# A change to a kernel

A Trainium2 kernel in raw Bass. Each change is traced through the code before it is run; then its result is given, and at the end why.

## The inputs

From the reference program:

~~~python
D_MODEL = 1024
BATCH = 1
SEQ = 512
DEPTH = 2
N_EVEN = (DEPTH + 1) // 2
N_ODD = DEPTH // 2
HG_HEADS = 4
HG_DK = 128
HG_DV = 128
HG_WIDTH = HG_HEADS * HG_DK
HG_CHUNK = 32
CV_CH = D_MODEL - HG_HEADS * HG_DV
CV_K = 31
IN_COLS = 4 * HG_WIDTH + 2 * CV_CH
POOL_WINDOWS = (2, 4, 8, 16)
POOL_GROUPS = len(POOL_WINDOWS)
POOL_CH = D_MODEL // POOL_GROUPS
MEM_LEN = 256
XA_HEADS = 4
XA_DH = D_MODEL // XA_HEADS
D_FF = -(-(8 * D_MODEL) // (3 * 256)) * 256
ALPHA = (2 * DEPTH) ** 0.25
BETA = (8 * DEPTH) ** -0.25
LN_EPS = 1e-5
RMS_EPS = 1e-6
N_A_LAYERS = DEPTH // 2
N_B_LAYERS = DEPTH - N_A_LAYERS
GLA_HEADS = 4
GLA_KEY_DIM = D_MODEL // 2
GLA_VAL_DIM = D_MODEL
GLA_HK = GLA_KEY_DIM // GLA_HEADS
GLA_HV = GLA_VAL_DIM // GLA_HEADS
GLA_GATE_RANK = 16
GLA_GATE_NORM = 16.0
GLA_CHUNK = 64
A_PROJ = 2 * GLA_KEY_DIM + 2 * GLA_VAL_DIM + GLA_GATE_RANK
SWA_HEAD_DIM = 64
SWA_Q_HEADS = D_MODEL // SWA_HEAD_DIM
SWA_GROUP = 8
SWA_KV_HEADS = SWA_Q_HEADS // SWA_GROUP
def setup_inputs(seed=0):
    out = dict(first_inputs(seed))
    for name, value in second_inputs(seed + 1).items():
        if name != "x":
            out[name + "_2"] = value
    return out
def setup_inputs(seed=0):
    import zlib
    import numpy as np
    out = dict(_drawn_inputs(seed))
    spreads = {}
    factors = {'lb_param': 4.502,
     'mem_ln_g': 8.0,
     'mem_ln_b': 3.469,
     'hg_norm_g': 8.0,
     'cv_b': 5.804,
     'cv_ln_g': 8.0,
     'cv_ln_b': 8.0,
     'pool_scale': 6.3,
     'a_onorm_2': 4.872,
     'kv_norm_2': 8.0,
     'b_sinks_2': 35.172,
     'ln_mlp_2': 3.784,
     'ln_final_2': 7.449}
    for name, (base, spread) in spreads.items():
        noise = np.random.default_rng([zlib.crc32(name.encode()), seed]).standard_normal(out[name].shape)
        drawn = base * np.exp(spread * noise) if base else spread * noise
        out[name] = __import__('jax').numpy.asarray(drawn.astype(out[name].dtype))
    for name, factor in factors.items():
        out[name] = (out[name] * factor).astype(out[name].dtype)
    return out
~~~

## The kernel

This version passes the check below. Parts that the changes do not touch are left out, as marked.

~~~python
import math
from contextlib import ExitStack
import numpy as np
import concourse.bass as bass
from concourse import mybir
F32 = mybir.dt.float32
F32R = mybir.dt.float32r
U32 = mybir.dt.uint32
ACT = mybir.ActivationFunctionType
ALU = mybir.AluOpType
AX = mybir.AxisListType
D, T, P = 1024, 512, 128
KT = D // P
TT = T // P
MEM = 256
MT = MEM // P
UNIT = 2048
# ... lines 18 to 31 left out
UNITS = {}
N_UNITS = 0
for _name, _n in STAGES:
    UNITS[_name] = N_UNITS
# ... lines 36 to 83 left out
FILL = {}
def plan_banks():
    used, full = [0] * 8, [0] * 8
    def fill(key, bank, unit=None):
        FILL[key] = (bank, used[bank], 0, unit, full[bank] + 1, 0)
        used[bank] += 1
        full[bank] += unit is None
    def loop(trips, units_per_trip, fills):
# ... lines 92 to 94 left out
        for key, b, unit in fills:
            FILL[key] = (b, u[b], per[b], unit, v[b] + 1, per_full[b] if unit is None else units_per_trip)
            u[b] += 1
            v[b] += unit is None
        for b in range(8):
            used[b] += trips * per[b]
            full[b] += trips * per_full[b]
# ... lines 102 to 104 left out
        fill((stage, j, 1), 2 * (n % 2) + 1, n)
    def pairs(stage, n):
        for j in range(n):
            pair(stage, j)
# ... lines 109 to 115 stand in the diff
        fill((name, "sq"), 7)
    def gla():
        for h in range(HEADS + 1):
            if h < HEADS:
# ... lines 120 to 127 left out
            for t in range(TT):
# ... lines 129 to 155 left out
        def step(h):
            if h < HEADS:
                fill((name, "s", h, 0), 4)
                fill((name, "s", h, 1), 5)
            if h >= 2:
                for d in range(2):
                    fill((name, "o", h - 2, d), 2 * (h % 2) + d)
            if 1 <= h <= HEADS:
                fill((name, "pT", h - 1, 0), 6)
                fill((name, "pT", h - 1, 1), 7)
# ... lines 166 to 205 left out
    norm("memn")
    pairs("g", 2), pairs("a1", 1), pairs("q", 2), token_pair("v", 0, TT)
    linear_attention("hg", HG_FILLER)
    norm("cvn")
    for l in range(2):
        if l == 0:
            pairs("mixo", 4)
# ... lines 213 to 219 stand in the diff
            pool_values(0)
            for g in range(4):
                if g < 3:
                    pool_values(g + 1)
                pool_means(g)
        norm(f"mixn{l}")
        if l == 0:
            pairs(FILLER["mixn0"], 2)
        else:
            token_pair(FILLER["mixn1"], 0, MT)
# ... lines 230 to 270 left out
FILLER = {"mixn0": "mk1a", "xan0": "mk1b", "ffnn0": "mv1a", "mixn1": "mv1b"}
SUMMED = 2
# ... lines 273 to 281 left out
class Tally:
    def __init__(self, eng, sem):
        self.eng, self.sem, self.n, self.i, self.per = eng, sem, 0, None, 0
    def step(self, ins):
        ins.then_inc(self.sem, 1)
        self.n += 1
        return self.n
    def wait(self, n=None):
        self.eng.wait_ge(self.sem, at(self.i, self.per, self.n if n is None else n))
# ... lines 291 to 296 left out
class Seen:
    def __init__(self, eng, sems):
        self.eng, self.sems, self.n = eng, sems, {}
    def next(self, name, k=1):
        self.n[name] = self.n.get(name, 0) + k
        self.eng.wait_ge(self.sems[name], self.n[name])
    def skip(self, name, k):
        self.n[name] = self.n.get(name, 0) + k
# ... lines 305 to 331 left out
def build(nc, x, mem, params, consts, table, w_gk2, sinks, w, out):
    scratch = nc.dram_tensor("rel_scratch", [16, 384], F32, kind="Internal").ap()
    with ExitStack() as ctx:
        def sb(stack, name, shape, dt=F32):
            return stack.enter_context(nc.sbuf_tensor(name, shape, dt))
        def new_sem(name):
            return ctx.enter_context(nc.semaphore(name))
# ... lines 339 to 351 left out
        act_steps, dve_steps, out_stored = new_sem("act_steps"), new_sem("dve_steps"), new_sem("out_stored")
# ... lines 353 to 355 left out
        ones = sb(ctx, "ones", [P, P])
# ... lines 357 to 374 left out
        xs = sb(ctx, "xs", [P, KT, T])
# ... lines 376 to 380 left out
        sum_x = sb(ctx, "sum_x", [P, T])
        sum_q = sb(ctx, "sum_q", [P, T])
        sq = sb(ctx, "sq", [P, 2, T])
        mean = sb(ctx, "mean", [P, T])
        rstd = sb(ctx, "rstd", [P, T])
# ... lines 386 to 404 left out
        keys, values = [mk, mk1], [mv, mv1]
# ... lines 406 to 457 left out
        def bank(key):
            return banks[FILL[key][0]]
        def wait_full(eng, key, i=None):
            b, _, _, unit, n, per = FILL[key]
            if unit is None:
                eng.wait_ge(bank_full[b], at(i, per, n))
            else:
                eng.wait_ge(unit_used, at(i, per, unit + 1))
        def wait_free(eng, key, i=None):
            b, n, per = FILL[key][:3]
            if n:
                eng.wait_ge(bank_free[b], at(i, per, n))
        def wait_drained(eng, key, i=None):
            b, n, per = FILL[key][:3]
            eng.wait_ge(bank_free[b], at(i, per, n + 1))
        def free(ins, key):
            ins.then_inc(bank_free[FILL[key][0]], 1)
# ... lines 475 to 478 left out
        def pair_keys(stage, n=4):
            return [(stage, j, m) for j in range(n) for m in range(2)]
        def last_down_keys(name):
            return [(name, "last", "d", m) for m in range(KT)]
# ... lines 483 to 486 left out
        def _(sp):
            def load(s, n):
                sp.dma_start(w_raw[:, s, :], w[n, :, :]).then_inc(raw_loaded[s], 16)
            sp.dma_start(xs[:, 0:2, :], x[:, 0:2, :]).then_inc(x_loaded[0], 16)
            half = UNIT // 2
            sp.dma_start(w_raw[:, 0, 0:half], w[0, :, 0:half]).then_inc(first_half_loaded, 16)
            sp.dma_start(xs[:, 2:4, :], x[:, 2:4, :]).then_inc(x_loaded[1], 16)
            sp.dma_start(w_raw[:, 0, half:], w[0, :, half:]).then_inc(raw_loaded[0], 16)
            for c in range(2, 4):
                sp.dma_start(xs[:, 2 * c:2 * c + 2, :], x[:, 2 * c:2 * c + 2, :]).then_inc(x_loaded[c], 16)
# ... lines 497 to 502 left out
            for k in range(KT):
                sp.wait_ge(sem["out_ready"], k + 1)
                sp.dma_start(out[:, k, :], xs[:, k, :]).then_inc(out_stored, 16)
            sp.wait_ge(out_stored, 16 * KT)
        @block.gpsimd
        def _(pool):
# ... lines 509 to 511 left out
            pool.memset(ones[:, :], 1.0).then_inc(ones_ready, 1)
# ... lines 513 to 542 left out
        def _(pe):
            seen = Seen(pe, sem)
            def mm(dst, a, b, start, stop):
                return pe.matmul(dst, a, b, start=start, stop=stop)
# ... lines 547 to 550 left out
            def full(ins, key):
                b, _, _, unit, _, _ = FILL[key]
                ins.then_inc(bank_full[b] if unit is None else unit_used, 1)
# ... lines 554 to 559 left out
            def feature_unit(stage, j, src=xtile, n=T, ready=None):
# ... lines 561 to 565 left out
                for k in range(KT):
                    if ready:
                        ready(k)
                    for m in range(2):
                        last = mm3(bank((stage, j, m))[:, 0:n], weights(c, k * 256 + m * P, P), src(k), k == 0, k == KT - 1)
                        if k == KT - 1:
                            full(last, (stage, j, m))
            def token_half(stage, p, half, src, tiles):
                c = UNITS[stage] + 2 * p + half
                pe.wait_ge(w_lo_ready, c + 1)
                for t in range(tiles):
                    key = (stage, p, t)
                    if half == 0:
                        wait_free(pe, key)
                    for k in range(KT // 2):
                        h, l = src(KT // 2 * half + k)
                        last = mm3(bank(key)[:, :], (h[:, t * P:(t + 1) * P], l[:, t * P:(t + 1) * P]),
                                   weights(c, k * T, T), half == 0 and k == 0, half == 1 and k == KT // 2 - 1)
                    if half == 1:
# ... lines 585 to 590 stand in the diff
                    wait_free(pe, mean_)
                    for k in range(tiles - SUMMED):
                        wait_tile(k)
                        mm(bank(mean_)[:, :], ones[:, :], x_at(k), k == 0, False)
                seen.next("sq_used", tiles - SUMMED - 1)
                if not all_tiles:
                    wait_free(pe, mean_)
                    mm(bank(mean_)[:, :], ones[:, :], sum_x[:, :], True, False)
                wait_free(pe, sq_)
                mm(bank(sq_)[:, :], ones[:, :], sum_q[:, :], True, False)
                for k in range(tiles - SUMMED, tiles):
# ... lines 602 to 606 left out
                seen.skip("sq_ready", tiles - SUMMED)
# ... lines 608 to 611 left out
            def xs_at(k):
                return xs[:, k, :]
            def residual_norm(name, keys_, all_tiles=False):
                layer_norm_sums(name, xs_at, lambda k: wait_drained(pe, keys_[k]), all_tiles=all_tiles)
            def rms_norm_sums(name):
                key = (name, "sq")
                seen.next("sq_used", KT - SUMMED - 1)
                wait_free(pe, key)
                mm(bank(key)[:, :], ones[:, :], sum_q[:, :], True, False)
                squares_of_last(key)
# ... lines 622 to 629 left out
            def linear_attention(name, chunk, q, k, states, kend, kpad, v_at, dv, filler):
# ... lines 631 to 633 left out
                def unit(j):
# ... lines 635 to 730 left out
            def cross_attention(l):
                name = f"xa{l}"
                def step(h):
                    if h < HEADS:
                        wait_drained(pe, (f"xq{l}", h, 1))
                        for g in range(2):
                            key = (name, "s", h, g)
                            wait_free(pe, key)
                            for t in range(2):
                                for d in range(2):
                                    f = 2 * h + d
                                    last = mm(bank(key)[:, t * MEM:(t + 1) * MEM],
                                              qf[:, f, (2 * g + t) * P:(2 * g + t + 1) * P], keys[l][:, f, :], d == 0, d == 1)
                            full(last, key)
                    if h >= 2:
                        g = h - 2
                        if l == 1 and g == 0:
                            wait_drained(pe, ("mv1b", 0, 1))
                        if h >= HEADS:
                            out_tiles(l, range(2 * (h - HEADS), 2 * (h - HEADS) + 2))
                        for mt in range(MT):
                            wait_drained(pe, (name, "pT", g, mt))
                        for d in range(2):
                            key = (name, "o", g, d)
                            wait_free(pe, key)
                            for mt in range(MT):
                                v = mt * D + g * 2 * P + d * P
                                last = mm(bank(key)[:, :], values[l][:, v:v + P], pT[:, g % 2, mt, :], mt == 0, mt == 1)
                            full(last, key)
                    if 1 <= h <= HEADS:
                        g = h - 1
                        seen.next("p_ready")
                        for mt in range(MT):
                            key = (name, "pT", g, mt)
                            wait_free(pe, key)
                            for t in range(TT):
                                last = pe.transpose(bank(key)[:, t * P:(t + 1) * P],
                                                    pr[:, g % 2, t, mt * P:(mt + 1) * P], ident[:, :])
                            full(last, key)
                return step
            def chunks(name, ready):
                U, base, gate = UNITS[name], chunk_base[name], gated[name]
# ... lines 773 to 865 left out
            def pool_values(g):
# ... lines 867 to 869 left out
                for half in range(2):
                    wait_free(pe, ("pool", "z", g, half))
# ... lines 872 to 882 left out
            def pool_means(g):
                for half in range(2):
                    wait_drained(pe, ("pool", "z", g, half))
                for m in range(2):
                    key = ("pool", 0, 2 * g + m)
                    wait_free(pe, key)
                    for t in range(TT):
                        last = mm(bank(key)[:, t * P:(t + 1) * P], zt[:, g, t, m * P:(m + 1) * P],
                                  window[:, 1 if t == 0 else 0, g, 0:P], True, t == 0)
                        if t:
                            last = mm(bank(key)[:, t * P:t * P + BAND - P], zt[:, g, t - 1, m * P:(m + 1) * P],
                                      window[:, 0, g, P:BAND], False, True)
                    full(last, key)
            for l in range(2):
                filler(FILLER[f"mixn{l}"])
# ... lines 898 to 900 left out
                for j in range(1, 4):
                    feature_unit(f"xo{l}", j)
                residual_norm(f"xan{l}", pair_keys(f"xo{l}"))
# ... lines 904 to 910 stand in the diff
                    pe.wait_ge(window_loaded, 16)
                    for g in range(4):
# ... lines 913 to 919 stand in the diff
            def first_queries(k):
                if k == 0:
                    pe.wait_ge(w_lo_ready, c + 2)
                    for m in range(2):
                        wait_free(pe, ("gq", 0, m))
                for m in range(2):
                    last = mm3(bank(("gq", 0, m))[:, :], weights(c + 1, k * 256 + m * P, P), xtile(k), k == 0, k == KT - 1)
                    if k == KT - 1:
                        full(last, ("gq", 0, m))
# ... lines 929 to 961 left out
            def tile_and_sums(name):
                def ready(k):
                    tile_ready(k)
                    if k == 2:
                        rms_norm_sums(name)
# ... lines 967 to 970 left out
            def bias_tile(m):
                wait_free(pe, ("bias", m))
                full(mm(bank(("bias", m))[:, :], flip[:, :], sf[:, m * T:(m + 1) * T], True, True), ("bias", m))
# ... lines 974 to 980 stand in the diff
            feature_unit("sk", 0, ytile, ready=kv_ready)
            for m in range(2, 8):
                bias_tile(m)
# ... lines 984 to 988 left out
            full(last, ("sv", 0, 0))
            qv = sf[:, :].rearrange("p (k t) -> p k t", k=KT)
            def swa(it):
# ... lines 992 to 995 left out
                if it < SWA_ITEMS:
                    hp, nn = it // 2, it % 2
                    if nn == 0:
                        wait_drained(pe, ("sq", hp // 2, hp % 2))
                    keys_ = [("swa", "s", it, j) for j in range(2)]
                    for j in range(2):
                        wait_free(pe, keys_[j])
# ... lines 1003 to 1013 left out
                    half_unit("sq", 1 + it // 4, it // 2 % 2, range(4 * (it % 2), 4 * (it % 2) + 4), xtile)
# ... lines 1015 to 1061 left out
            feature_unit("sq", 0, ready=tile_ready)
            wait_drained(pe, ("sv", 0, 0))
            wait_free(pe, ("svT", 0))
            for t in range(TT):
                a = slice(t * P, (t + 1) * P)
                last = pe.transpose(bank(("svT", 0))[:, a], vf[:, a], ident[:, :])
            full(last, ("svT", 0))
            for it in range(SWA_ITEMS + 2):
                swa(it)
            half_unit("so", 0, 1, range(0, 7), ytile)
            half_unit("so", 0, 0, range(7, 8), ytile, head_ready)
            half_unit("so", 0, 1, range(7, 8), ytile)
# ... lines 1074 to 1080 stand in the diff
            steps = Tally(act, act_steps)
            def give(ins, name):
                ins.then_inc(sem[name], 1)
            def split_hi(c, i=None, per=0):
                if c >= N_UNITS:
                    return
                act.wait_ge(raw_loaded[c % 2], at(i, 8 * per, 16 * (c // 2 + 1)))
                if c >= 2:
                    act.wait_ge(unit_used, at(i, per, c - 1))
                act.activation(w_hi[:, c % 2, :], w_raw[:, c % 2, :], ACT.Copy).then_inc(w_hi_ready, 1)
            def drain(key, dst, src, func=ACT.Copy, i=None, **kw):
                wait_full(act, key, i)
                free(act.activation(dst, src, func, **kw), key)
            def drain_pair(stage, j, dst, n=T, func=ACT.Copy, **kw):
                for m in range(2):
                    drain((stage, j, m), dst(m), bank((stage, j, m))[:, 0:n], func, **kw)
            def high(k, src, scale=None, dst=None):
                kw = {} if scale is None else {"scale": scale}
                give(act.activation((xh if dst is None else dst)[:, k, :], src, ACT.Copy, **kw), "x_hi")
            def square(k, src):
                if k == 2 or k >= 4:
                    seen.next("sq_used")
                give(act.activation(sq[:, k % 2, :], src, ACT.Square), "sq_ready")
            def inverse_root(dst, name):
                steps.step(act.activation(dst, dst, ACT.Ln))
                steps.wait()
                give(act.activation(dst, dst, ACT.Exp, scale=-0.5), name)
            def mean_stats(name, n, count=T, split=None):
                if split:
# ... lines 1110 to 1117 stand in the diff
                wait_drained(act, (name, "sq"))
                inverse_root(rstd[:, :], "rstd_ready")
            def apply_norm(param, l, then, n, stage=None, between=None):
                def copy_out(j):
                    if stage[:2] == "mk":
                        f = 4 * "ab".index(stage[3]) + 2 * j
                        drain_pair(stage, j, lambda m: mk1[:, f + m, :], MEM)
                    else:
                        f = 512 * "ab".index(stage[3])
                        for t in range(MT * j):
                            drain((stage, 0, t), mv1[:, t * D + f:t * D + f + T], bank((stage, 0, t))[:, :])
                for k in range(KT):
                    if stage is None:
                        if k == 4 and n is not None:
# ... lines 1132 to 1140 stand in the diff
                    then(k)
            def behind(name):
                if name == "ffnn1":
                    return UNITS["gq"]
                return UNITS[FILLER[name]] + 1 if name in FILLER else None
# ... lines 1146 to 1149 left out
            def high_of_xs(k):
                own_xn()
                high(k, xs[:, k, :])
            def residual(keys, c0, n_units, norm, n=D, first=0, gain=None):
                for j in range(n_units):
                    if j >= first:
                        split_hi(c0 + j + 1)
                    for m in range(2):
                        k = 2 * j + m
                        wait_drained(act, keys[k])
# ... lines 1160 to 1170 left out
            def chunks(name, final_squares=True):
                U, base, gate = UNITS[name], chunk_base[name], gated[name]
# ... lines 1173 to 1192 left out
                def down(c, i=None):
                    split_hi(c + 1, i, per)
# ... lines 1195 to 1200 left out
                    down(c + 2 * k_ + 1, i)
                c += trips * per
                if not gate:
                    up("late", c, 2 * trips + 1)
# ... lines 1205 to 1210 stand in the diff
            def linear_attention(name, chunk, b_, eb, kend, kpad, scale, dv, out_tile, filler, last_values, before_last=None):
                def prepare(h):
                    if h == 0:
                        seen.next("b_ready", HEADS)
# ... lines 1215 to 1217 left out
                    give(act.activation(eb[:, :], b_[:, h, :], ACT.Exp, scale=scale), "eb_ready")
                    give(act.activation(kend[:, :], b_[:, h, :], ACT.Exp, scale=-scale), "eb_ready")
                def unit(j):
# ... lines 1221 to 1283 left out
                def step(h):
                    if h >= 2:
                        key = (name, "pT", h - 2, 0)
                        drain(key, pT[:, h % 2, 0, :], bank(key)[:, :])
                    if h < HEADS:
                        seen.next("rowmax_ready")
                        for t in range(TT):
                            key = (name, "s", h, t // 2)
                            last = act.activation(pr[:, h % 2, t, :], bank(key)[:, (t % 2) * MEM:(t % 2 + 1) * MEM], ACT.Exp,
                                                  bias=rmax[:, h % 2, t:t + 1], accum_out=rsum[:, h % 2, t:t + 1])
                            if t % 2:
                                free(last, key)
                    if h >= 2:
                        for d in range(2):
                            key = (name, "o", h - 2, d)
                            wait_full(act, key)
                            high(2 * (h - 2) + d, bank(key)[:, :])
# ... lines 1301 to 1304 left out
            for half in range(2):
                a = slice(half * UNIT // 2, (half + 1) * UNIT // 2)
                act.wait_ge(raw_loaded[0] if half else first_half_loaded, 16)
                act.activation(w_hi[:, 0, a], w_raw[:, 0, a], ACT.Copy).then_inc(w_hi_ready if half else sem["first_hi"], 1)
# ... lines 1309 to 1315 left out
            U = UNITS["ag0"]
# ... lines 1317 to 1346 left out
            steps.wait()
# ... lines 1348 to 1352 left out
            def values_out():
                for t in range(TT):
                    drain(("v", 0, t), hv[:, t, :], bank(("v", 0, t))[:, :])
            split_hi(UNITS["v"] + 1)
            split_hi(UNITS["v"] + 2)
# ... lines 1358 to 1361 left out
            linear_attention("hg", 32, hb, heb, henb, kend_hg, 1.0, 1, lambda h, d: hq[:, h, :], HG_FILLER,
                             values_out, conv_squares)
            mean_stats("cvn", 512)
            for k in range(4):
                seen.next("zn_ready")
# ... lines 1367 to 1375 stand in the diff
                queries_ahead(lambda j: j and split_hi(UNITS[f"xq{l}"] + j + 1),
                              lambda j: drain_pair(f"xq{l}", j, lambda m: qf[:, 2 * j + m, :], scale=0.0625),
                              cross_attention(l), HEADS + 2)
                residual(pair_keys(f"xo{l}"), UNITS[f"xo{l}"], 4, f"xan{l}")
                stage = FILLER.get(f"xan{l}")
# ... lines 1381 to 1387 stand in the diff
                    seen.skip("tile_ready", POOL_TILES)
                    def values_out(g):
                        for half in range(2):
                            key = ("pool", "z", g, half)
                            drain(key, zt[:, g, 2 * half:2 * half + 2, :],
                                  bank(key)[:, :].rearrange("p (t n) -> p t n", t=2))
                    def scaled(k):
                        seen.next("tile_ready")
                        give(act.activation(xs[:, k, :], xs[:, k, :], ACT.Copy, scale=ALPHA), "scaled")
                    def pool_square(k):
                        wait_drained(act, ("pool", 0, k))
                        square(k, xs[:, k, :])
                    def between(k, copy_out):
                        if k == 2:
# ... lines 1402 to 1426 stand in the diff
                own_xn()
                high(k, xs[:, k, :], col("mix2_g0", k))
                square(k, xs[:, k, :])
            apply_norm("ffn", 1, first_rms, None)
            split_hi(UNITS["gq"] + 1)
            rms_stats("r0")
            split_hi(UNITS["gq"] + 2)
            for h in range(HEADS):
                z = gb[:, h, :]
                wait_drained(act, ("gkz", h))
                t = sq[:, h % 2, :]
# ... lines 1438 to 1440 left out
                steps.wait()
                steps.step(act.activation(t, t, ACT.Exp, scale=-1.0))
                steps.wait()
# ... lines 1444 to 1454 left out
            def gated_values_out(p):
                for t in range(TT):
                    key = ("gv", p, t)
                    drain(key, gv[:, t, p * T:(p + 1) * T], bank(key)[:, :], scale=rtok[:, t:t + 1])
# ... lines 1459 to 1471 left out
            def drain_bias(m):
                key = ("bias", m)
                drain(key, bias[:, 2 * m:2 * m + 2, :], bank(key)[:, :].rearrange("p (h k) -> p h k", h=2), scale=-1.0)
# ... lines 1475 to 1520 left out
        def _(dve):
# ... lines 1522 to 1524 left out
            def give(ins, name):
                ins.then_inc(sem[name], 1)
                made[name] = made.get(name, 0) + 1
            def own(name):
                dve.wait_ge(sem[name], made[name])
            def split_lo(c, i=None, per=0):
                if c >= N_UNITS:
                    return
                dve.wait_ge(w_hi_ready, at(i, per, c + 1))
                dve.tensor_tensor(w_lo[:, c % 2, :], w_raw[:, c % 2, :], w_hi[:, c % 2, :].bitcast(F32), ALU.subtract)\
                   .then_inc(w_lo_ready, 1)
            def rest(k, src, gain=None, hi=None, lo=None):
                h, l = (xh if hi is None else hi)[:, k, :].bitcast(F32), (xl if lo is None else lo)[:, k, :]
                seen.next("x_hi")
# ... lines 1539 to 1557 stand in the diff
            def residual(keys, c0, n_units, has_mean, alpha=None, first=0):
                for j in range(n_units):
                    if j >= first:
                        split_lo(c0 + j + 1)
                    for m in range(2):
                        k = 2 * j + m
                        add(k, keys[k], alpha)
                        sums_behind(k, keys, has_mean)
            def sums_behind(k, keys, has_mean):
                last = KT - SUMMED - 1
                for j in (k - 1, k) if k == last else (k - 1,):
                    if 1 <= j and k <= last:
                        wait_drained(dve, keys[j])
                        add_to_sums(j, has_mean, xs_at)
            def add(k, key, alpha=None, i=None):
                wait_full(dve, key, i)
                if alpha is None:
                    free(dve.tensor_tensor(xs[:, k, :], xs[:, k, :], bank(key)[:, :], ALU.add), key)
                else:
                    free(dve.scalar_tensor_tensor(xs[:, k, :], xs[:, k, :], alpha, bank(key)[:, :], ALU.mult, ALU.add), key)
# ... lines 1578 to 1584 stand in the diff
                give(dve.tensor_scalar(r, r, 0.0, LN_EPS, ALU.max, ALU.add), "var_ready")
# ... lines 1586 to 1618 stand in the diff
                give(rest(k, xs[:, k, :]), "tile_ready")
            def scale_residual():
                for k in range(KT):
                    last = dve.tensor_scalar(xs[:, k, :], xs[:, k, :], ALPHA, None, ALU.mult)
                steps.step(last)
                steps.wait()
            def late_rest(gain, l):
                for k in range(KT):
                    give(rest(k, xs[:, k, :], col(f"{gain}_g{l}", k)), "tile_ready")
            def chunks(name, has_mean):
                U, base, gate = UNITS[name], chunk_base[name], gated[name]
                hid, hh, hl = (fh, fhh, fhl) if gate else (mh, mhh, mhl)
# ... lines 1631 to 1633 left out
                def up(tag, c, chunk, i=None):
# ... lines 1635 to 1648 left out
                    if not gate:
                        for m in range(2):
                            h = hid[:, chunk % 2, m, :]
                            wait_drained(dve, (name, tag, "u", m), i)
                            dve.scalar_tensor_tensor(h, h, 0.0, h, ALU.max, ALU.mult).then_inc(sem["hf_ready"], 1)
# ... lines 1654 to 1671 left out
                if not gate:
                    up("late", c, 2 * trips + 1)
                    down("late", c + k_)
                    c += k_ + 1
# ... lines 1676 to 1682 stand in the diff
                for j in range(TAPS):
                    for m in range(2):
                        ct = 2 * pair + m
                        a, u = cacc[:, ct, :], cu[:, m, j:j + T]
                        wj = col("cv_w", ct * TAPS + j)
                        if j == 0:
                            ins = dve.tensor_scalar(a, u, wj, col("cv_b", ct), ALU.mult, ALU.add)
                        else:
                            dve.wait_ge(dve_steps, done[m])
                            ins = dve.scalar_tensor_tensor(a, u, wj, a, ALU.mult, ALU.add)
# ... lines 1693 to 1702 left out
            def linear_attention(name, chunk, q, k, b_, eb, kend, mask, states, dv, out_tile, gate_at, gain_at, filler, after_first=None, before_last=None):
# ... lines 1704 to 1707 left out
                def prepare(h):
# ... lines 1709 to 1713 left out
                    steps.wait()
# ... lines 1715 to 1717 left out
                def unit(j):
# ... lines 1719 to 1721 left out
                def state_steps(h, t):
# ... lines 1723 to 1726 left out
                    for c in range(n):
# ... lines 1728 to 1734 left out
                        else:
                            ins = dve.scalar_tensor_tensor(to, states[:, (i % slots) * w_:(i % slots + 1) * w_],
# ... lines 1737 to 1740 left out
                        else:
                            steps.step(ins)
                            steps.wait()
                def normed(h):
                    seen.next("rstd_ready")
                    for d in range(dv):
                        o = out_tile(h, d)
                        steps.step(dve.tensor_tensor(o, o, rstd[:, :], ALU.mult))
                        steps.wait()
# ... lines 1750 to 1796 left out
            def cross_attention(l):
                name = f"xa{l}"
                def step(h, unit=None):
                    if 2 <= h < HEADS + 2:
                        key = (name, "pT", h - 2, 1)
                        wait_full(dve, key)
                        free(dve.tensor_copy(pT[:, h % 2, 1, :], bank(key)[:, :]), key)
                    if 1 <= h <= HEADS:
                        g = h - 1
                        wait_drained(dve, (name, "s", g, 1))
                        wait_drained(dve, (name, "s", g, 0))
                        steps.step(dve.reciprocal(rinv[:, g % 2, :], rsum[:, g % 2, :]))
                        steps.wait()
                        for t in range(TT):
                            p_ = pr[:, g % 2, t, :]
                            last = dve.tensor_scalar(p_, p_, rinv[:, g % 2, t:t + 1], None, ALU.mult)
                        give(last, "p_ready")
                    if unit is not None:
                        split_lo(unit)
                    if h < HEADS:
                        for g in range(2):
                            key = (name, "s", h, g)
                            wait_full(dve, key)
                            m = rmax[:, h % 2, 2 * g:2 * g + 2]
                            last = dve.reduce_max(m, bank(key)[:, :].rearrange("p (t n) -> p t n", t=2), AX.X)
                        steps.step(last)
                        steps.wait()
                        m = rmax[:, h % 2, :]
                        give(dve.tensor_scalar(m, m, -1.0, None, ALU.mult), "rowmax_ready")
                    if h >= 3:
                        for d in range(2):
                            key = (name, "o", h - 3, d)
                            wait_full(dve, key)
                            free(rest(2 * (h - 3) + d, bank(key)[:, :]), key)
# ... lines 1831 to 1848 left out
            steps.wait()
            steps.step(dve.tensor_tensor(lbm[:, :], lbm[:, :], lbp[:, 2, :], ALU.max))
            steps.wait()
# ... lines 1852 to 1854 left out
            steps.wait()
            steps.step(dve.tensor_tensor(lbm[:, :], lbm[:, :], lbs[:, 2, :], ALU.add))
            steps.wait()
            steps.step(dve.reciprocal(lbm[:, :], lbm[:, :]))
            steps.wait()
            steps.step(dve.tensor_tensor(lb0[:, :], lbs[:, 0, :], lbm[:, :], ALU.mult))
            steps.wait()
# ... lines 1862 to 1886 left out
            for j in range(2):
                split_lo(UNITS["g"] + j + 1)
                taps(9)
                for m in range(2):
# ... lines 1891 to 1893 left out
                    free(dve.tensor_tensor(hg[:, h, :], hg[:, h, :], bank(key)[:, :], ALU.mult), key)
            split_lo(UNITS["a1"] + 1)
            variance("memn", D, MEM)
            taps(99)
            own("conv_ready")
            conv_input("a1", "ag1", cacc[:, 2:4, :])
# ... lines 1900 to 1906 stand in the diff
            split_lo(UNITS["q"] + 2)
            taps(12)
            seen.next("memn_ready")
            give(dve.tensor_tensor(meml[:, :, :], mk[:, :, :], memh[:, :, :].bitcast(F32), ALU.subtract), "mem_ready")
            split_lo(UNITS["v"] + 1)
            dve.memset(sum_x[:, :], 0.0)
            dve.wait_ge(scan32_loaded, 16)
            for h in range(HEADS):
                seen.next("logf_ready")
                give(dve.tensor_tensor_scan(hb[:, h, :], sum_q[:, :], hb[:, h, :], 0.0, ALU.mult, ALU.add), "b_ready")
            taps(4)
            split_lo(UNITS["v"] + 2)
# ... lines 1919 to 1929 left out
            split_lo(UNITS["mixo"] + 1)
            normalise("cvn", 512, lambda k: cacc[:, k, :], 4, lambda k: give(rest(4 + k, cacc[:, k, :]), "tile_ready"))
            residual(pair_keys("mixo"), UNITS["mixo"], 4, True, ALPHA, first=1)
            for l in range(2):
                stage = FILLER[f"mixn{l}"]
                normalise(f"mixn{l}", D, xs_at, KT, rest_of_xs, UNITS[stage], stage)
                step = cross_attention(l)
                split_lo(UNITS[f"xq{l}"] + 2)
                for h in range(HEADS + 3):
                    step(h, UNITS[f"xq{l}"] + 3 + h if h < 2 else None)
                residual(pair_keys(f"xo{l}"), UNITS[f"xo{l}"], 4, True, ALPHA)
                stage = FILLER.get(f"xan{l}")
# ... lines 1942 to 1955 stand in the diff
                add_to_sums(k, False, xs_at)
            normalise("ffnn1", D, xs_at, KT, first_rms, UNITS["glr"], split_behind=2)
            split_lo(UNITS["gq"] + 1)
            mean_square(("r0", "sq"), D)
# ... lines 1960 to 1962 left out
            free(dve.tensor_tensor(glow, bank(key)[:, :], rstd[:, :], ALU.mult), key)
            for j in range(2):
                if j == 1:
                    split_lo(UNITS["gq"] + 2)
# ... lines 1967 to 2035 left out
            steps.wait()
            for m in range(8):
                wait_drained(dve, ("bias", m))
            def swa(it):
                if 1 <= it <= SWA_ITEMS:
                    g = it - 1
                    for j in range(2):
# ... lines 2043 to 2045 left out
                        steps.wait()
                        steps.step(dve.reciprocal(d_, d_))
                        steps.wait()
# ... lines 2049 to 2168 left out
~~~

## The check

Each version is built for the chip and then run in the instruction-level simulator with its race detector on. The run must end, and the outputs must be finite and agree with the reference within bounds. A version can fail by a data race, a semaphore race, a deadlock, NaN or inf, wrong values, a read of memory that it has not written, or a refusal by the build. The simulator fills memory that was never written with NaN and refuses most reads of bytes that still belong to an earlier tile.

## Change 1, to the kernel above

~~~diff
--- before.py
+++ after.py
@@ -109,7 +109,7 @@
     def token_pair(stage, p, tiles):
         n = UNITS[stage] + 2 * p + 1
         for t in range(tiles):
-            fill((stage, p, t), t if tiles == TT else 2 * (p % 2) + t, n if t == tiles - 1 else None)
+            fill((stage, p, t), t if tiles == TT else 2 * (n % 2) + t, n if t == tiles - 1 else None)
     def norm(name, has_mean=True):
         if has_mean:
             fill((name, "mean"), 6)
@@ -213,7 +213,7 @@
         else:
             def pool_values(g):
                 for half in range(2):
-                    fill(("pool", "z", g, half), 2 * ((g + 1) % 2) + half, UNITS["pool"] if 2 * g + half == KT - 1 else None)
+                    fill(("pool", "z", g, half), 2 * ((g + UNITS["pool"]) % 2) + half, UNITS["pool"] if 2 * g + half == KT - 1 else None)
             def pool_means(g):
                 for m in (2 * g, 2 * g + 1):
                     fill(("pool", 0, m), (6 + m) % 4 + 4)
@@ -585,6 +585,27 @@
                         full(last, key)
                 if half == 0:
                     last.then_inc(unit_used, 1)
+            def late_norm_sums(name, keys_, has_mean=True):
+                mean_, sq_ = (name, "mean"), (name, "sq")
+                def tile_sum(k):
+                    wait_drained(pe, keys_[k])
+                    return mm(bank(mean_)[:, :], ones[:, :], xs[:, k, :], k == KT - 2, k == KT - 1)
+                def square_of(k):
+                    seen.next("sq_ready")
+                    return mm(bank(sq_)[:, :], ones[:, :], sq[:, k % 2, :], k == KT - 2, k == KT - 1)
+                seen.skip("sq_ready", KT - SUMMED)
+                if has_mean:
+                    wait_free(pe, mean_)
+                    tile_sum(KT - 2)
+                wait_free(pe, sq_)
+                square_of(KT - 2)
+                seen.next("sq_used", KT - SUMMED - 1)
+                if has_mean:
+                    mm(bank(mean_)[:, :], ones[:, :], sum_x[:, :], False, False)
+                mm(bank(sq_)[:, :], ones[:, :], sum_q[:, :], False, False)
+                if has_mean:
+                    full(tile_sum(KT - 1), mean_)
+                full(square_of(KT - 1), sq_)
             def layer_norm_sums(name, x_at, wait_tile, tiles=KT, all_tiles=False):
                 mean_, sq_ = (name, "mean"), (name, "sq")
                 if all_tiles:
@@ -904,7 +925,7 @@
                 if l == 0:
                     filler(FILLER["xan0"])
                 chunks(f"ffn{l}", tile_ready)
-                residual_norm(f"ffnn{l}", last_down_keys(f"ffn{l}"))
+                late_norm_sums(f"ffnn{l}", last_down_keys(f"ffn{l}"))
                 if l == 0:
                     filler(FILLER["ffnn0"])
                     pool_values(0)
@@ -913,7 +934,7 @@
                         if g < 3:
                             pool_values(g + 1)
                         pool_means(g)
-                    residual_norm("mixn1", [("pool", 0, m) for m in range(KT)])
+                    late_norm_sums("mixn1", [("pool", 0, m) for m in range(KT)])
             c = UNITS["glr"]
             pe.wait_ge(w_lo_ready, c + 1)
             wait_free(pe, ("glr", 0, 0))
@@ -974,7 +995,7 @@
             def kv_ready(k):
                 tile_ready(k)
                 if k == 3:
-                    rms_norm_sums("r2")
+                    late_norm_sums("r2", None, False)
             bias_tile(0)
             bias_tile(1)
             ytile = lambda k: (yh[:, k, :], yl[:, k, :])
@@ -1074,7 +1095,7 @@
             for j in range(1, 4):
                 feature_unit("so", j, ytile)
             chunks("mlp1", tile_and_sums("r3"))
-            rms_norm_sums("fin")
+            late_norm_sums("fin", None, False)
         @block.scalar
         def _(act):
             seen = Seen(act, sem)
@@ -1110,8 +1131,13 @@
                     split_hi(split)
                 key = (name, "mean")
                 wait_full(act, key)
-                give(act.activation(mean[:, 0:count], bank(key)[:, 0:count], ACT.Copy, scale=1.0 / n), "mean_ready")
-                free(act.activation(rstd[:, 0:count], bank(key)[:, 0:count], ACT.Square, scale=1.0 / n), key)
+                if name == "memn":
+                    act.activation(mean[:, 0:count], bank(key)[:, 0:count], ACT.Copy, scale=1.0 / n)
+                mean_square = act.activation(rstd[:, 0:count], bank(key)[:, 0:count], ACT.Square, scale=1.0 / n)
+                if name == "memn":
+                    free(mean_square, key)
+                else:
+                    give(mean_square, "mean_ready")
                 seen.next("var_ready")
                 inverse_root(rstd[:, 0:count], "rstd_ready")
             def rms_stats(name):
@@ -1132,9 +1158,9 @@
                             split_hi(n + 1)
                     elif between:
                         between(k, copy_out)
-                    elif k in (1, 4):
-                        copy_out(k // 3)
-                        split_hi(n + 2 + k // 3)
+                    elif k in (2, 6):
+                        copy_out(k // 4)
+                        split_hi(n + 2 + k // 4)
                     seen.next("zn_ready")
                     give(act.activation(xs[:, k, :], xs[:, k, :], ACT.Identity, scale=col(f"{param}_g{l}", k),
                                         bias=col(f"{param}_b{l}", k)), "xn_ready")
@@ -1205,6 +1231,8 @@
                     down(c + k_)
                     c += k_ + 1
                 down(c)
+                if gate:
+                    act.preload_act_table_set("natural_log_exp_and_others")
                 for k in range(KT):
                     wait_drained(act, (name, "last", "d", k))
                     square(k, xs[:, k, :])
@@ -1367,9 +1395,9 @@
                 steps.step(act.activation(cacc[:, k, :], cacc[:, k, :], ACT.Silu, scale=col("cv_g", k), bias=col("cv_lb", k)))
                 steps.wait()
                 high(4 + k, cacc[:, k, :])
+            act.preload_act_table_set("natural_log_exp_and_others")
             residual(pair_keys("mixo"), UNITS["mixo"], 4, None, first=1)
             for l in range(2):
-                act.preload_act_table_set("natural_log_exp_and_others")
                 mean_stats(f"mixn{l}", D, split=behind(f"mixn{l}"))
                 stage = FILLER[f"mixn{l}"]
                 apply_norm("mix", l, high_of_xs, UNITS[stage], stage)
@@ -1381,7 +1409,6 @@
                 apply_norm("xa", l, high_of_xs, UNITS[stage or f"ffn{l}"], stage)
                 act.preload_act_table_set("silu_and_others")
                 chunks(f"ffn{l}")
-                act.preload_act_table_set("natural_log_exp_and_others")
                 mean_stats(f"ffnn{l}", D, split=behind(f"ffnn{l}"))
                 if l == 0:
                     n = UNITS[FILLER["ffnn0"]] + 2
@@ -1402,25 +1429,21 @@
                             split_hi(n)
                         if k == 4:
                             copy_out(1)
+                        if k == 6:
                             values_out(0)
-                        if k == 6:
-                            values_out(1)
                     apply_norm("ffn", 0, high_of_xs, n - 2, FILLER["ffnn0"], between)
-                    split_hi(n + 1)
-                    scaled(0)
-                    scaled(1)
-                    values_out(2)
-                    scaled(2)
-                    scaled(3)
+                    values_out(1)
+                    for k in range(4):
+                        scaled(k)
                     pool_square(0)
                     pool_square(1)
-                    values_out(3)
-                    scaled(4)
-                    scaled(5)
+                    split_hi(n + 1)
+                    values_out(2)
                     pool_square(2)
                     pool_square(3)
-                    scaled(6)
-                    scaled(7)
+                    values_out(3)
+                    for k in range(4, KT):
+                        scaled(k)
                     for k in range(4, KT):
                         pool_square(k)
             def first_rms(k):
@@ -1539,19 +1562,35 @@
                 if gain is None:
                     return dve.tensor_tensor(l, src, h, ALU.subtract)
                 return dve.scalar_tensor_tensor(l, src, gain, h, ALU.mult, ALU.subtract)
-            def add_to_sums(k, has_mean, x_at, tiles=KT):
-                if k == 0 or k >= tiles - SUMMED:
-                    return
+            def add_to_sum_x(k, x_at):
+                if k > 1:
+                    dve.wait_ge(dve_steps, sum_step[0])
+                sum_step[0] = steps.step(dve.tensor_tensor(sum_x[:, :], x_at(0) if k == 1 else sum_x[:, :], x_at(k), ALU.add))
+            def add_to_sum_q(k, tiles=KT):
                 seen.next("sq_ready", 2 if k == 1 else 1)
-                if has_mean:
-                    if k > 1:
-                        dve.wait_ge(dve_steps, sum_step[0])
-                    sum_step[0] = steps.step(dve.tensor_tensor(sum_x[:, :], x_at(0) if k == 1 else sum_x[:, :], x_at(k), ALU.add))
                 if k > 1:
                     own("sq_used")
                 give(dve.tensor_tensor(sum_q[:, :], sq[:, 0, :] if k == 1 else sum_q[:, :], sq[:, k % 2, :], ALU.add), "sq_used")
                 if k == tiles - SUMMED - 1:
                     seen.skip("sq_ready", SUMMED)
+            def add_to_sums(k, has_mean, x_at, tiles=KT):
+                if k == 0 or k >= tiles - SUMMED:
+                    return
+                if has_mean:
+                    add_to_sum_x(k, x_at)
+                add_to_sum_q(k, tiles)
+            def sums_between(k, keys, has_mean):
+                if 2 <= k <= 4:
+                    wait_drained(dve, keys[k - 1])
+                    add_to_sums(k - 1, has_mean, xs_at)
+                if k == 5:
+                    add_to_sum_q(4)
+                if k == 6:
+                    if has_mean:
+                        for j in (4, 5):
+                            wait_drained(dve, keys[j])
+                            add_to_sum_x(j, xs_at)
+                    add_to_sum_q(5)
             sum_step = [0]
             def xs_at(k):
                 return xs[:, k, :]
@@ -1578,7 +1617,8 @@
             def variance(name, n, count=T):
                 key = (name, "sq")
                 wait_full(dve, key)
-                wait_drained(dve, (name, "mean"))
+                if name == "memn":
+                    wait_drained(dve, (name, "mean"))
                 r = rstd[:, 0:count]
                 free(dve.scalar_tensor_tensor(r, bank(key)[:, 0:count], 1.0 / n, r, ALU.mult, ALU.subtract), key)
                 wait_drained(dve, key)
@@ -1586,33 +1626,39 @@
             def mean_square(key, n):
                 wait_full(dve, key)
                 free(dve.tensor_scalar(rstd[:, :], bank(key)[:, :], 1.0 / n, RMS_EPS, ALU.mult, ALU.add), key)
-            def normalise(name, n, x_at, tiles, then, unit=None, stage=None, split_behind=None, split_ahead=None):
+            def normalise(name, n, x_at, tiles, then, unit=None, stage=None, split_behind=None):
                 centred = {}
                 def centre(k):
-                    centred[k] = steps.step(dve.tensor_tensor(x_at(k), x_at(k), mean[:, :], ALU.subtract))
+                    if k == tiles - 1:
+                        free(dve.scalar_tensor_tensor(x_at(k), bank(key)[:, :], -1.0 / n, x_at(k), ALU.mult, ALU.add), key)
+                    else:
+                        centred[k] = steps.step(dve.scalar_tensor_tensor(x_at(k), bank(key)[:, :], -1.0 / n, x_at(k),
+                                                                         ALU.mult, ALU.add))
+                key = (name, "mean")
+                if stage:
+                    split_lo(unit + 1)
                 seen.next("mean_ready")
                 centre(0)
                 variance(name, n)
                 for k in range(1, 4):
                     centre(k)
-                if stage:
-                    split_lo(unit + 1)
                 seen.next("rstd_ready")
                 for k in range(tiles):
-                    if stage and k == 2 and split_ahead is None:
-                        split_lo(unit + 2)
-                    steps.wait(centred[k])
+                    if k == tiles - 1:
+                        wait_drained(dve, key)
+                    else:
+                        steps.wait(centred[k])
                     give(dve.tensor_tensor(x_at(k), x_at(k), rstd[:, :], ALU.mult), "zn_ready")
                     if k + 4 < tiles:
                         centre(k + 4)
-                    if k == split_ahead:
-                        split_lo(unit + 2)
                     if k:
                         then(k - 1)
+                    if stage and k == 2:
+                        split_lo(unit + 2)
                     if k == split_behind:
                         split_lo(unit + 1)
                 then(tiles - 1)
-                if unit is not None and split_behind is None:
+                if unit is not None and split_behind is None and name != "ffnn0":
                     split_lo(unit + 3 if stage else unit + 1)
             def rest_of_xs(k):
                 seen.skip("xn_ready", 1)
@@ -1676,7 +1722,7 @@
                 keys = last_down_keys(name)
                 for k in range(KT):
                     add(k, keys[k])
-                    sums_behind(k, keys, has_mean)
+                    sums_between(k, keys, has_mean)
                 split_lo(c + 1)
             def conv_taps(pair):
                 done = [0, 0]
@@ -1900,7 +1946,6 @@
             conv["it"] = conv_taps(1)
             split_lo(UNITS["q"] + 1)
             seen.next("rstd_ready")
-            seen.next("mean_ready")
             steps.step(dve.tensor_tensor(mk[:, :, :], mk[:, :, :], mean[:, 0:MEM].unsqueeze(1).broadcast_to([P, KT, MEM]), ALU.subtract))
             steps.wait()
             give(dve.tensor_tensor(mk[:, :, :], mk[:, :, :], rstd[:, 0:MEM].unsqueeze(1).broadcast_to([P, KT, MEM]), ALU.mult), "memz_ready")
@@ -1942,14 +1987,16 @@
                 normalise(f"xan{l}", D, xs_at, KT, rest_of_xs, UNITS[stage or f"ffn{l}"], stage)
                 chunks(f"ffn{l}", True)
                 if l == 0:
-                    normalise("ffnn0", D, xs_at, KT, rest_of_xs, UNITS[FILLER["ffnn0"]], FILLER["ffnn0"], split_ahead=3)
+                    normalise("ffnn0", D, xs_at, KT, rest_of_xs, UNITS[FILLER["ffnn0"]], FILLER["ffnn0"])
                     keys = [("pool", 0, m) for m in range(KT)]
                     for k in range(KT):
                         seen.next("scaled")
                         wait_full(dve, keys[k])
                         free(dve.scalar_tensor_tensor(xs[:, k, :], bank(keys[k])[:, :], col("pool_s", k), xs[:, k, :],
                                                       ALU.mult, ALU.add), keys[k])
-                        sums_behind(k, keys, True)
+                        sums_between(k, keys, True)
+                        if k == 3:
+                            split_lo(UNITS["mv1b"])
             def first_rms(k):
                 seen.skip("xn_ready", 1)
                 give(rest(k, xs[:, k, :], col("mix2_g0", k)), "tile_ready")
~~~

### Trace

1. The hunks, in order.
- `token_pair`: short pairs take banks by `n % 2` instead of `p % 2`.
- `pool_values` plan: z banks by `g + UNITS["pool"]`.
- New `late_norm_sums` on PE, for ffnn, mixn1, r2, fin; touches banks 6 and 7, `sq_ready`, `sq_used`.
- `mean_stats`: the `mean` copy and the `free` stay for memn only; otherwise the Square gives `mean_ready`.
- `apply_norm`: copies out at k = 2, 6.
- Table preloads move into `chunks` and ahead of the mixo `residual`.
- ACT pool section is reordered.
- `add_to_sums` is split; new `sums_between`.
- `variance` waits for the mean bank for memn only.
- `normalise` centres from the mean bank, frees it, and moves the `split_lo` calls.
- The memn `seen.next("mean_ready")` goes.
- DVE pool loop: `sums_between`, and `split_lo(UNITS["mv1b"])` at k = 3.

2. Accumulation in `late_norm_sums`. Mean: `tile_sum(6)` starts, `sum_x` adds, `tile_sum(7)` stops. Squares: `square_of(6)` starts, `sum_q` adds, `square_of(7)` stops. The printed plan has `fill((name, "mean"), 6)` and `fill((name, "sq"), 7)`, so neither start clears the other group's bits. PE counts per norm: `sq_ready` skip 6 plus two nexts, 8 squares; `sq_used` next 5, the DVE gives for k = 1..5. ACT's `square` waits at k = 2, 4, 5, 6, 7, also 5.

3. Is `sum_x` complete when PE reads it? At k = 6 `sums_between` issues `add_to_sum_x(4)`, `add_to_sum_x(5)`, then `add_to_sum_q(5)`, whose give is the fifth `sq_used`. PE waits for that give. `layer_norm_sums` had the same kind of edge, `sum_x` add ahead of the `sq_used` give, with a `sq_ready` wait first; the add remains earlier on the DVE queue than the instruction that signals. Each `add_to_sum_x(j)` follows `wait_drained(dve, keys[j-…])` for its own tile (k−1 for 1..3, j for 4, 5), and tile 0 was drained on the same wait chain as before. Closed by `seen.next("sq_used", KT - SUMMED - 1)`.

4. Do the `sq` slots survive? Square 6 overwrites slot 0 after the fourth `sq_used`, which is the give of `add_to_sum_q(4)`, the reader of square 4. Square 7 waits for the fifth, the reader of square 5. PE reads slot 0 after `sq_ready` 7 and slot 1 after 8. No cycle: square 6 needs add 6 and `add_to_sum_q(4)` at k = 5; `add_to_sum_q(5)` needs square 5, which needs the third `sq_used`, given at k = 4.

5. `mean_ready` counts. memn: no give now, and the DVE next is removed. Other norms: one give in `mean_stats`, one next in `normalise`. memn's `mean` is written before the Exp that gives `rstd_ready`, with ACT's `steps.wait()` on the later Ln between; DVE reads after `seen.next("rstd_ready")`. memn's bank is still freed by the Square, and `variance` still waits for it.

6. Mean bank, bank 6. ACT's Square reads it after `wait_full`; DVE reads it only after `mean_ready`, the completion of that Square. The Trainium skill, page PSUM — Partial Sum Buffer, warns that read against read by two engines in one bank collides, and this wait separates them. `variance` reads `rstd` after the same wait. The free rides on `centre(tiles - 1)`: for 8 tiles issued at k = 3, for cvn (4 tiles) in the first loop; exactly one free per fill. `wait_drained(dve, key)` orders that centring before its scaling. Operands: one PSUM input, fp32 SBUF output, `x − sum/n` with n = 1024 or 512, which matches the old `mean`.

7. Can the later free of bank 6 deadlock? Centre 7 needs `rstd_ready`, `then(0..1)` and `split_lo(unit + 2)` at k = 2. That split needs `split_hi(n + 2)`, which ACT issues at k = 2 after `copy_out(0)`, before zn 2 is awaited but after it is given. `split_hi(n + 2)` waits `unit_used ≥ n + 1`, the first filler unit, which needs only `w_lo` n and a bank in 0–3. `split_lo(unit + 1)` at the head needs `split_hi(behind(name))`, the first act of `mean_stats`. ACT at k = 6 does `copy_out(1)` and `split_hi(n + 3)`; zn 6 and 7 need `then(4)`, `then(5)`, whose `high` calls precede or follow without a cycle: zn 6 comes after `then(4)`, `high(5)` was issued at k = 5, zn 7 after `then(5)`.

8. `w_lo_ready` order around ffnn0, with U = `UNITS["mv1a"]`. DVE splits U+1, then U+2 at k = 2, skips U+3, and splits `UNITS["mv1b"]` in the pool loop. ACT splits `n = U+2` at k = 2 and `n + 1` after `pool_square(1)`. The old ACT line pairs U+2 with the pool unit, so U+3 is mv1b; the STAGES list is left out. Same units, same order.

9. Pool section, run by hand. PE order: v0, v1, m0, v2, m1, v3, m2, m3; z alternates two bank pairs. ACT: `values_out(0)`, `values_out(1)`, scaled 0–3, `pool_square(0)` needs DVE pool 0, hence m0, which needs z0 drained: done. `split_hi(n + 1)` waits `unit_used ≥ n`, unit U+1, long finished; `raw_loaded` needs a loader wait that is left out. `values_out(2)` needs v2, whose banks z0 freed. m1 needs z1: drained. DVE k = 2 adds pool 2, then sums 1 (squares 0, 1 done); `square(2)` waits on that. DVE k = 3 sums 2 and then `split_lo(U+3)`, whose `split_hi` is already issued. It overwrites the slot of U+1, not the pool unit. `pool_square(3)` needs only pool 3. `values_out(3)`: v3 follows m1 and uses z1's banks. Scaled 4–7, then squares 4–7 with `sq_used` 2..5 as in step 4. Pool keys use banks 6, 7, 4, 5, 6, 7, 4, 5; pool 0 waits for the ffnn0 free from step 6, inside `normalise`. The mixn1 mean fill waits for pool 4's free.

10. Bank renumbering. `token_pair` fills, waits and drains all go through `FILL`, so counts follow the plan. Unit-tagged fills use `unit_used`, unchanged. With mv1a ending at unit U+1 and z0 at parity of U+2, the two take opposite pairs; `wait_free` covers either case provided frees per bank come in plan order. ACT drains mv1a at k = 4 before z0 at k = 6. For mixn1, mv1b is drained by `copy_out(1)` at k = 6, two tiles; `copy_out(0)` drains none.

11. r2 and fin. `keys_` is None but `tile_sum` is not called without a mean. fin uses `chunks("mlp1")` with `sums_between`, five gives. The r2 producers are partly left out; the totals match the removed `rms_norm_sums`. Preloads: moved ahead of Square calls only; mixn1 follows ffnn0 with Copy, Square and Identity between, so the Ln and Exp set is still active. `first_rms` and the ffnn1 `split_behind=2` path are unchanged.

12. Weighing. No certain fault was found. The riskiest new access is the DVE read of bank 6 in `centre`, closed by `seen.next("mean_ready")` on the completed Square and by the free on the last centring. Second is the `sum_x` read of step 3; third, a cycle through loader lines that are left out. The forecast is a pass.

Verdict before the run: it passes the check (chance of passing: 72 in 100).

### Result

The version passed the check.

## Why change 1 passed

A near version failed with a data race:

~~~text
PsumBankConflict: PSUM bank conflict (core 0): Activation READ(bank6) and the earlier DVE READ(bank6) both use PSUM bank 6, partitions 0-31, and nothing orders them: the earlier instruction is DVE instruction #288 and engine Activation is only synchronized with DVE instructions through #285.
[cut]
~~~

From that version to this one:

~~~diff
--- before.py
+++ after.py
@@ -1620,6 +1620,4 @@
                 if name == "memn":
                     wait_drained(dve, (name, "mean"))
-                else:
-                    seen.next("mean_ready")
                 r = rstd[:, 0:count]
                 free(dve.scalar_tensor_tensor(r, bank(key)[:, 0:count], 1.0 / n, r, ALU.mult, ALU.subtract), key)
@@ -1640,5 +1638,5 @@
                 if stage:
                     split_lo(unit + 1)
-                wait_full(dve, key)
+                seen.next("mean_ready")
                 centre(0)
                 variance(name, n)
~~~

The change gives the mean's sum in bank 6 two readers in every norm but memn: ACT's `mean_square = act.activation(rstd[:, 0:count], bank(key)[:, 0:count], ACT.Square, ...)` reads it, and so does DVE's `centre`, where before the change DVE read the SBUF tile `mean` and only ACT read that sum in PSUM. The rule comes from the Trainium skill, page PSUM — Partial Sum Buffer: two engines on one bank and quadrant at once collide, reads against reads included. The message applies the same rule.

The line that holds it is `seen.next("mean_ready")` ahead of `centre(0)`. The increment rides on the Square itself, so every DVE read of the bank follows ACT's read, and PE's full signal is inherited through ACT's `wait_full(act, key)`. The single `free` on `centre(tiles - 1)` keeps PE out until the last read.

The near version had `wait_full(dve, key)` there and waited for `mean_ready` only inside `variance`, after `centre(0)`. Both engines were released by the same PE signal. "Activation READ(bank6) and the earlier DVE READ(bank6)" is likely the Square against the first `centre(0)`; the message gives only DVE instruction #288. That version on the chip: not run.

The trace in hindsight. The forecast was right. Step 6 decided it, naming the read-against-read collision and the `mean_ready` wait.

Step 7 is false in "before zn 2 is awaited but after it is given": nothing orders ACT's `split_hi(n + 2)` after DVE's give of zn 2; ACT reaches it after `high(1)`. No cycle follows, since DVE gives zn 2 before `split_lo(unit + 2)`.

Steps 8, 9 and 11 rested on left-out lines: STAGES, the loader wait, the r2 producers. Step 3 rested on DVE queue order and likeness to `layer_norm_sums`. Step 3 is false in "tile 0 was drained on the same wait chain as before": the old `add_to_sums` waited for `sq_ready`, and so for ACT's wait on tile 0, ahead of the `sum_x` add, while the new one adds first, with only the wait for tile 1 and DVE order before it. Step 11 is false in "Square calls only": the mixo `residual` also issues `ACT.Copy` through `split_hi`. The pass settles these for the simulator only.

To carry over. When a change moves a read from an SBUF copy to the PSUM bank and another engine still reads that bank, check that one reader's first access waits on the other reader's completion. A shared wait on the matmul's full signal does not order the two.
